# A change to a kernel

A Trainium2 kernel in raw Bass. Each change is traced through the code before it is run; then its result is given, and at the end why.

## The inputs

From the reference program:

~~~python
D_MODEL = 1024
BATCH = 1
SEQ = 256
DEPTH = 1
DEC_BATCH = 8
DEC_SEQ = 1
PAST_LEN = 2048
PAGE_SIZE = 128
D_CONV = D_MODEL
CONV_W = 3
N_RET_HEADS = 4
RET_DK = D_MODEL // N_RET_HEADS
RET_DV = 2 * RET_DK
RET_QK = N_RET_HEADS * RET_DK
RET_VDIM = N_RET_HEADS * RET_DV
RET_CHUNK = 128
ROPE_BASE = 10000.0
N_EXPERTS = 32
TOP_K = 4
D_FF = D_MODEL
SWIGLU_ALPHA = 1.702
SWIGLU_LIMIT = 7.0
EXPERT_BLOCK = 128
NORM_EPS = 1e-5
SPLIT_WIDTHS = (D_CONV, D_CONV, D_CONV, RET_QK, RET_QK, RET_VDIM, RET_VDIM, D_MODEL, D_MODEL)
N_IN_COLS = sum(SPLIT_WIDTHS)
kernel_name = "hybrid_conv_retention_moe_step"
_drawn_inputs = setup_inputs
def setup_inputs(seed: int = 0) -> dict:
    key = jax.random.key(seed)
    ks = jax.random.split(key, 20)
    f32 = jnp.float32
    nrm = lambda k, s, sc: jax.random.normal(k, s, f32) * sc
    return {
        "x_prompt": nrm(ks[0], (BATCH, SEQ, D_MODEL), 1.0),
        "x_sample": nrm(ks[1], (DEC_BATCH, DEC_SEQ, D_MODEL), 1.0),
        "state_conv": nrm(ks[2], (DEPTH, DEC_BATCH, CONV_W - 1, D_CONV), 0.5),
        "state_ret": nrm(ks[3], (DEPTH, DEC_BATCH, N_RET_HEADS, RET_DK, RET_DV), 0.1),
        "norm1": 1.0 + nrm(ks[4], (DEPTH, D_MODEL), 0.02),
        "w_in": nrm(ks[5], (DEPTH, D_MODEL, N_IN_COLS), D_MODEL ** -0.5),
        "conv_w": nrm(ks[6], (DEPTH, CONV_W, D_CONV), CONV_W ** -0.5),
        "w_a": nrm(ks[7], (DEPTH, D_CONV, D_MODEL), D_CONV ** -0.5),
        "w_b": nrm(ks[8], (DEPTH, RET_VDIM, D_MODEL), RET_VDIM ** -0.5),
        "w_o": nrm(ks[9], (DEPTH, D_MODEL, D_MODEL), D_MODEL ** -0.5),
        "norm2": 1.0 + nrm(ks[10], (DEPTH, D_MODEL), 0.02),
        "w_router": nrm(ks[11], (DEPTH, D_MODEL, N_EXPERTS), D_MODEL ** -0.5),
        "b_router": nrm(ks[12], (DEPTH, N_EXPERTS), 0.01),
        "w_e1": nrm(ks[13], (DEPTH, N_EXPERTS, D_MODEL, 2 * D_FF), D_MODEL ** -0.5),
        "b_e1": nrm(ks[14], (DEPTH, N_EXPERTS, 2 * D_FF), 0.02),
        "w_e2": nrm(ks[15], (DEPTH, N_EXPERTS, D_FF, D_MODEL), D_FF ** -0.5),
        "b_e2": nrm(ks[16], (DEPTH, N_EXPERTS, D_MODEL), 0.02),
        "norm_f": 1.0 + nrm(ks[17], (D_MODEL,), 0.02),
    }
def setup_inputs(seed=0):
    import zlib
    import numpy as np
    out = dict(_drawn_inputs(seed))
    spreads = {}
    factors = {'b_router': 2.813, 'b_e1': 5.501, 'b_e2': 6.277, 'norm_f': 2.87}
    for name, (base, spread) in spreads.items():
        noise = np.random.default_rng([zlib.crc32(name.encode()), seed]).standard_normal(out[name].shape)
        drawn = base * np.exp(spread * noise) if base else spread * noise
        out[name] = __import__('jax').numpy.asarray(drawn.astype(out[name].dtype))
    for name, factor in factors.items():
        out[name] = (out[name] * factor).astype(out[name].dtype)
    return out
~~~

## The kernel

This version passes the check below. Parts that the changes do not touch are left out, as marked.

~~~python
import concourse.bass as bass
from concourse import mybir
from contextlib import ExitStack
import numpy as np
F32 = mybir.dt.float32
BF16 = mybir.dt.bfloat16
I32 = mybir.dt.int32
ALU = mybir.AluOpType
ACT = mybir.ActivationFunctionType
AX = mybir.AxisListType
D = 1024
LP = 256
NS = 8
T = LP + NS
TT = 3
ROWS = (128, 128, NS)
KD = D // 128
H = 4
DK = D // H
DV = 2 * DK
NV = DV // 128
PAST = 2048
E = 32
TOP = 4
SLOTS = 64
PAIRS = E // 2
MAX_ROUNDS = -(-T // SLOTS)
ALPHA = 1.702
LIMIT = 7.0
EPS = 1e-5
PRIMED = 1
ADDS = 5
ADD_BANKS = (3, 6, 7, 4, 2)
TURN_BANKS = (5, 3)
LATE_BANKS = (0, 1)
Y_BANKS = (4, 2)
ADD_TILES = ((0, 0), (0, 1), (1, 0), (1, 1))
TILE_ORDER = (2, 0, 1)
SPLITS = ((0, 2, 0, D), (0, 0, 0, D), (1, 2, 0, D), (1, 0, 0, D),
          (0, 1, 0, D // 2), (0, 1, D // 2, D), (1, 1, 0, D // 2), (1, 1, D // 2, D))
RANKED = 4096.0
RING = 12
CH = 2048
MIXER_CHUNKS = 5 * RING
W1_CHUNKS = 4
W2_CHUNKS = W1_CHUNKS // 2
W1_KS, W2_FS = KD // W1_CHUNKS, KD // W2_CHUNKS
PAIR_CHUNKS = 2 * (W1_CHUNKS + W2_CHUNKS)
WIDE = W1_KS * 2 * D
SLOT_CHUNKS = WIDE // CH
RING_SLOTS = RING // SLOT_CHUNKS
WIDE_SLOTS = RING_SLOTS + 2
USES = 2 * PAIR_CHUNKS // WIDE_SLOTS
FIRST_ORDER = (0, 1, 2, 3, 6, 4, 5, 7, 8, 9, 10, 11)
COUNTED = PAIR_CHUNKS - 4
C_ID = 0
C_TRI = C_ID + 128
C_KDEC = C_TRI + 128
C_SLOT = C_KDEC + 2 * H
C_THR = C_SLOT + SLOTS
C_PICK = C_THR + MAX_ROUNDS
C_COS = C_PICK + E + 2
C_SIN, C_COSK, C_SINK = C_COS + T, C_COS + 2 * T, C_COS + 3 * T
C_MASK = C_COS + 4 * T
N_CONST = C_MASK + H * LP
TABLE_PARTS = (0, C_COS, C_MASK, N_CONST)
W_CB, W_CC, W_CH, W_Q, W_K, W_V, W_G, W_GA, W_GB = (0, 1024, 2048, 3072, 4096, 5120, 7168, 9216, 10240)
R_STATE, R_CONV, R_NORM, R_NORM2, N_PAR = 0, 2 * NS, 2 * NS + 3, 2 * NS + 4, 2 * NS + 5
def gamma(h):
    return 1.0 - 2.0 ** (-5 - h)
# ... lines 71 to 94 left out
def mixer_parts():
    def columns(name, row, c, last):
        return [(name, row + 512 * half, c, last) for half in range(2)]
    for g in range(2):
# ... lines 99 to 117 left out
def slot_of(half, n):
    return (PAIR_CHUNKS * half + n) % WIDE_SLOTS
def filling(two, half, n):
    return USES * two + (PAIR_CHUNKS * half + n) // WIDE_SLOTS + 1
def filling_alone(r, half, n, last):
    late = slot_of(half, n) >= WIDE_SLOTS // 2
    now = (PAIR_CHUNKS * half + n) // WIDE_SLOTS
    return (USES + (2 if late else 1)) * r + ((USES + now - (0 if late else 1)) if last else now + 1)
def laid_out_mixer(inputs):
    parts = [inputs[name][0, row:row + 512, c:c + 512].reshape(4, 128, 512).transpose(1, 0, 2)
             for name, row, c, _ in mixer_parts()]
    for n in range(2):
        parts[n] = parts[n].reshape(128, 4, 4, 128).transpose(0, 2, 1, 3).reshape(128, 4, 512)
    return np.ascontiguousarray(np.stack(parts)).reshape(MIXER_CHUNKS, 128, CH)
def laid_out_experts(inputs):
    w1 = np.asarray(inputs["w_e1"][0]).reshape(PAIRS, W1_CHUNKS, 2 * W1_KS, 128, 2 * D).transpose(0, 1, 3, 2, 4)
    w2 = np.asarray(inputs["w_e2"][0]).reshape(PAIRS, W2_CHUNKS, 2 * W2_FS, 128, D).transpose(0, 1, 3, 2, 4)
    out = np.empty((PAIRS, PAIR_CHUNKS // 2, 128, 2 * WIDE), np.float32)
    out[:, :W1_CHUNKS].reshape(w1.shape)[...] = w1
    out[:, W1_CHUNKS:].reshape(w2.shape)[...] = w2
    return out
def along_partitions(rows):
    return np.ascontiguousarray(rows.T.reshape(KD, 128, len(rows)).transpose(1, 0, 2))
def laid_out_rows(inputs):
    return along_partitions(np.concatenate((inputs["state_conv"][0].reshape(2 * NS, D), inputs["conv_w"][0],
                                            inputs["norm1"], inputs["norm2"])))
def laid_out_tail(inputs):
    p = np.arange(128)
    same_row = (p[:, None] % 32 == p[None, :] % 32).astype(np.float32)
    return np.concatenate([same_row, np.repeat(inputs["norm_f"].reshape(4, 256), 32, axis=0)], axis=1)
PROJ_BANKS = 3
RS_BANK, TURN_BANK, SUM_BANK = 3, 4, 5
DEFERRED = (0, 1, 2)
STEP_EVERY = 6.2
VALUES_TO_STEP = 18.0
CONV_ORDER = (("cc", 0), ("ch", 0), ("cc", 1), ("cb", 0), ("ch", 1))
def mixer_order():
    main = []
    def proj(name, work=3.6):
        main.extend([(("proj", name, j), work) for j in range(4)])
# ... lines 158 to 179 left out
    order, due, held, summed, ends = [], [], [], [], []
    now, last, n = 0.0, 0.0, 0
    values_at = {}
    for event, work in main:
        order.append(event)
        now += work
        if event[0] == "vs":
            values_at[event[1]] = now
        if work < 2.0:
            continue
        if ends:
            order.append(ends.pop(0))
        if summed:
            order.append(("step", summed[0]))
            if summed[0] % NS == NS - 1:
                ends += [(what, summed[0] // NS) for what in ("rsT", "sqr", "ss")]
            summed.pop()
        if held:
# ... lines 198 to 213 left out
    at = {e: i for i, e in enumerate(order)}
# ... lines 215 to 219 left out
def bank_plan(order):
    count, plan = [0] * 8, {}
    def use(name, bank):
        count[bank] += 1
        plan[name] = (bank, count[bank])
    use("x_sums", SUM_BANK)
    n = 0
    for event in order:
        what, *which = event
        if what in ("proj", "v"):
            use(event, n % PROJ_BANKS)
            n += 1
        elif what == "step" and which[0] % NS == 0:
            use(("rs", which[0] // NS), RS_BANK)
        elif what in ("rsT", "kt"):
            use(event, TURN_BANK)
        elif what in ("sc", "ss"):
            use(event, SUM_BANK)
        elif what in ("out", "st"):
            use((what, which[0], 0), 6)
            use((what, which[0], 1), 7)
        elif what == "ct":
            use(event, TURN_BANK)
    use(("wo", 2, 0), 4)
    for t in range(2):
        for c in range(2):
            use(("wo", t, c), 2 * t + c)
    use(("hT", 2, 0), 0)
    for n, (t, g) in enumerate([(0, 0), (0, 1), (1, 0), (1, 1)]):
        use(("hT", t, g), 5 + n % 3)
    use("logits", 1)
    use("last_logits", 6)
    use("rank", 2)
    use("count", 1)
    use(("st", 0, 0), 0)
    use(("st", 0, 1), 4)
    use(("kt", 1), 3)
    use(("st", 1, 0), 3)
    use(("st", 1, 1), 2)
    return plan, count
def build(nc, a, o):
    order = mixer_order()
    plan, uses = bank_plan(order)
    ctx = ExitStack()
    with ctx:
        def sb(name, shape, dt=F32):
            return ctx.enter_context(nc.sbuf_tensor(name, shape, dt))
        def sem(name):
            return ctx.enter_context(nc.semaphore(name))
# ... lines 269 to 280 left out
        arena = sb("arena", [128, 21700])
        def view(at, *dims):
            n = int(np.prod(dims))
            assert at + n <= 21700
            v = arena[:, at:at + n]
            if len(dims) == 2:
                v = v.rearrange("p (a b) -> p a b", a=dims[0])
            if len(dims) == 3:
                v = v.rearrange("p (a b c) -> p a b c", a=dims[0], b=dims[1])
            return v
# ... lines 291 to 306 left out
        st = v_sb
# ... lines 308 to 313 left out
        S = [view(17480 + 1024 * n, 2, DV) for n in range(3)]
        vb = [view(20552 + 512 * n, DV) for n in range(2)]
        cc = view(8704, 4, T)
        U = view(9760, 4, T + 2)
# ... lines 318 to 335 left out
        P = view(2048, TT * 2 * SLOTS // 2).bitcast(BF16).rearrange("p (t s) -> p t s", s=SLOTS)
# ... lines 337 to 365 left out
        psum = [ctx.enter_context(nc.psum_tensor(f"bank{n}", [128, 512], F32)) for n in range(8)]
# ... lines 367 to 371 left out
        def mask(h, n):
            return cst[:, C_MASK + h * LP:C_MASK + h * LP + n]
        v_kept_dram = nc.dram_tensor("v_kept", (len(DEFERRED), 128, 2, DV), F32, kind="Internal").ap()
        k_kept_dram = nc.dram_tensor("k_kept", (len(DEFERRED), 128, 2, DK), F32, kind="Internal").ap()
        v_dram = nc.dram_tensor("v_decode", (H, NS, DV), F32, kind="Internal").ap()
        chunk = [sem(f"chunk{n}") for n in range(RING)]
        slot_in = [chunk[SLOT_CHUNKS * n] for n in range(RING_SLOTS)] + [sem("rT_slot_in"), sem("merged_slot_in")]
        slot_base = [MIXER_CHUNKS // RING] * RING_SLOTS + [0, 0]
        chunk_used = sem("chunk_used")
        piece = [sem(f"piece{n}") for n in range(W2_FS - 1)]
        filled = [sem(f"filled{n}") for n in range(8)]
        emptied = [sem(f"emptied{n}") for n in range(8)]
        x_in = [sem(f"x_in{t}") for t in range(TT)]
        cst_in = [sem(f"cst_in{n}") for n in range(3)]
        par_in, router_in, router_ready, row0_out = sem("par_in"), sem("router_in"), sem("router_ready"), sem("row0_out")
        const_set = sem("const_set")
# ... lines 388 to 399 left out
        S_scaled, S_new, S_read = sem("S_scaled"), sem("S_new"), sem("S_read")
        rq_half, rq_ready, rq_used = sem("rq_half"), sem("rq_ready"), sem("rq_used")
        sq_ready, sq_half, sq_sum = sem("sq_ready"), sem("sq_half"), sem("sq_sum")
        rT_ready, ctok_out, merged_ready = sem("rT_ready"), sem("ctok_out"), sem("merged_ready")
        saved, kept_read = sem("saved"), sem("kept_read")
        kept_in = [sem(f"kept_in{h}") for h in DEFERRED]
        ktok_ready = sem("ktok_ready")
        kT_turned, late_ktok, late_state, late_read = sem("kT_turned"), sem("late_ktok"), sem("late_state"), sem("late_read")
        kept_out = sem("kept_out")
        prepared = sem("prepared")
        late_in = sem("late_in")
        sumsq2, mean2, root2 = sem("sumsq2"), sem("mean2"), sem("root2")
        part_ready, rest_ready, parts_zero = sem("part_ready"), sem("rest_ready"), sem("parts_zero")
        h_decode, xps_ready = sem("h_decode"), sem("xps_ready")
        xn2_ready, below_max, gate_exp = sem("xn2_ready"), sem("below_max"), sem("gate_exp")
# ... lines 415 to 423 left out
        combined, added, round_done = sem("combined"), sem("added"), sem("round_done")
# ... lines 425 to 430 left out
        def fill(pe, name):
            bank, n = plan[name]
            if n > 1:
                pe.wait_ge(emptied[bank], n - 1)
            return psum[bank]
        def fills(ins, name):
            ins.then_inc(filled[plan[name][0]], 1)
        def read(eng, name):
            bank, n = plan[name]
            eng.wait_ge(filled[bank], n)
            return psum[bank]
        def empties(ins, name):
            ins.then_inc(emptied[plan[name][0]], 1)
        def was_read(eng, name):
            bank, n = plan[name]
            eng.wait_ge(emptied[bank], n)
        def was_filled(eng, name):
            bank, n = plan[name]
            eng.wait_ge(filled[bank], n)
        def bank_of_logits(t):
            return "last_logits" if t == 1 else "logits"
        w_mixer, w_pairs = a["w_mixer"], a["w_pairs"]
        @block.sync
        def _(sp):
            def load_tables(n):
                c = slice(TABLE_PARTS[n], TABLE_PARTS[n + 1])
                sp.dma_start(cst[:, c], a["tables"][:, c]).then_inc(cst_in[n], 16)
            mixer = [last for *_, last in mixer_parts()]
            assert len(mixer) == MIXER_CHUNKS
            def slot_free(n):
                was_filled(sp, mixer[n])
            def load_raw(half):
                sp.dma_start(x_raw[:, 4 * half:4 * half + 4, :], a["x_turned"][:, 4 * half:4 * half + 4, :]).then_inc(raw_in[half], 16)
            def load_first(j, n):
                c = slice(512 * j, 512 * (j + 1))
                sp.dma_start(ring[:, n, c], w_mixer[n][:, c]).then_inc(first_w[j][n] if j < 3 else chunk[n], 16)
# ... lines 467 to 487 left out
            def used(it, n):
# ... lines 489 to 494 left out
                else:
# ... lines 496 to 498 left out
                    else:
                        sp.wait_ge(chunk_used, COUNTED * it + (2 * (W1_CHUNKS - 1) + (W2_CHUNKS - 1) * e + part + 1))
            def load_pair(it, pair, half, first=False, alone=False, last=False):
                def is_free(n):
                    if n >= WIDE_SLOTS:
                        used(it, n - WIDE_SLOTS)
                    elif not first:
                        used(it - 1, n + PAIR_CHUNKS - WIDE_SLOTS)
                    elif n < RING_SLOTS:
                        for part in range(SLOT_CHUNKS):
                            slot_free(MIXER_CHUNKS - RING + SLOT_CHUNKS * n + part)
                    elif n == RING_SLOTS:
                        was_filled(sp, ("proj", ("wb", 1), 3))
                    else:
                        was_filled(sp, ("wo", 1, 1))
                        was_filled(sp, "logits")
                        was_filled(sp, "last_logits")
                for n in FIRST_ORDER if first else range(PAIR_CHUNKS):
                    at = slot_of(half, n)
                    dst = slots[at]
                    src = w_pairs[bass.ds(pair, 1), n // 2].rearrange("o p n -> p (o n)")
                    mine = src[:, WIDE * (n % 2):WIDE * (n % 2 + 1)]
                    if last and n == PAIR_CHUNKS - 1:
                        is_free(n)
                        for f in range(W2_FS):
                            sp.dma_start(dst[:, D * f:D * (f + 1)], mine[:, D * f:D * (f + 1)])\
                                .then_inc(piece[f] if f < W2_FS - 1 else slot_in[at], 16)
                    elif first or alone or last:
                        is_free(n)
                        sp.dma_start(dst, mine).then_inc(slot_in[at], 16)
                    elif n % 2 == 0:
                        is_free(n + 1)
                        sp.dma_start(wide_slots[at // 2], src).then_inc(slot_in[at], 16)
            def load_rest(r):
                load_pair(r * PAIRS + 1, 1, 1, alone=True)
                with sp.Fori(1, PAIRS // 2 - 1) as two:
                    load_pair(r * PAIRS + two * 2, two * 2, 0)
                    load_pair(r * PAIRS + two * 2 + 1, two * 2 + 1, 1)
                load_pair(r * PAIRS + (PAIRS - 2), PAIRS - 2, 0)
                load_pair(r * PAIRS + (PAIRS - 1), PAIRS - 1, 1, last=True)
# ... lines 539 to 548 left out
            sp.dma_start(nfb, a["norm_f"].rearrange("(o n) -> o n", o=1).to_broadcast([128, D])).then_inc(tail_in, 16)
            sp.wait_ge(kept_read, 4)
            sp.wait_ge(late_read, 2 * rounds)
            for i, h in ((1, 1), (2, 2)):
# ... lines 553 to 563 left out
        def _(pool):
# ... lines 565 to 575 left out
            def load(n):
                h, b = divmod(n, NS)
                if n >= 3:
                    pool.wait_ge(S_out[n % 3], 16 * (n // 3))
                    pool.wait_ge(S_read, n - 2)
                pool.dma_start(S[n % 3], src[b, h].rearrange("(k p) v -> p k v", p=128)).then_inc(S_in[n % 3], 16)
            def load_v(n):
                h, b = divmod(n, NS)
                if b == 0:
                    pool.wait_ge(vs_out[h % 2], 64 * (h // 2 + 1))
                if n >= 2:
                    pool.wait_ge(S_new, n - 1)
                pool.dma_start(vb[n % 2], v_dram[h, b:b + 1, :].to_broadcast([128, DV])).then_inc(vb_in[n % 2], 16)
# ... lines 589 to 605 left out
            for n in range(3):
                pool.wait_ge(S_out[n], 16 * len(range(n, total, 3)))
            pool.wait_ge(rT_ready, H)
            was_filled(pool, ("ss", H - 1))
# ... lines 610 to 613 left out
            pool.wait_ge(prepared, 1)
            pool.wait_ge(saved, 32 * len(DEFERRED))
            pool.dma_start(v_kept[0], v_kept_dram[0]).then_inc(kept_in[0], 16)
            pool.dma_start(k_kept[0], k_kept_dram[0]).then_inc(kept_in[0], 16)
# ... lines 618 to 625 left out
            def rest(i):
                part, t, lo, hi = SPLITS[i]
                n = ROWS[t]
                pool.wait_ge(part_ready, i + 1)
                is_part = xp[:, t, part, lo:hi] if t < 2 else sample_part[0:n, part, :]
                if part == 0:
                    src, dst = xn2[t][0:n, lo:hi], xn2[t][0:n, lo:hi]
                else:
                    src, dst = xn2[t][0:n, lo:hi], xp[:, t, 2, lo:hi] if t < 2 else sample_part[0:n, 2, :]
                    pool.wait_ge(rest_ready, SPLITS.index((0, t, lo, hi)) + 1)
                pool.tensor_tensor(dst, src, is_part, ALU.subtract).then_inc(rest_ready, 1)
            for i in range(4):
                rest(i)
# ... lines 639 to 648 left out
            with pool.Fori(0, rounds) as r:
# ... lines 650 to 662 left out
                pool.wait_ge(round_done, r + 1)
            pool.wait_ge(added, ADDS * PAIRS * rounds + ADDS)
            pool.wait_ge(tail_in, 32)
            pool.tensor_tensor(y_gained, hx[:, 1, 512:D], nfb[:, 512:D], ALU.mult).then_inc(gained, 1)
        @block.scalar
        def _(ac):
# ... lines 669 to 678 left out
            for event in order:
# ... lines 680 to 739 left out
                elif what == "st":
                    for g in range(2):
                        use = ("st", h, g)
                        bank = read(ac, use)
                        if g == 0:
                            was_filled(ac, ("out", H - 2, 1))
                            ac.wait_ge(saved, 32 * len(DEFERRED))
                        empties(ac.activation(st[:, g, :], bank[:, :], ACT.Copy), use)
                    for g in range(2):
                        was_read(ac, ("st", h, g))
                    ac.dma_start(o["ret_prompt"][0, 0, h].rearrange("(k p) v -> p k v", p=128), st[:, :, :]).then_inc(st_out, 16)
                elif what == "sqr":
                    was_read(ac, ("rsT", h))
# ... lines 753 to 793 left out
            def norm2(t):
                n = ROWS[t]
                ac.activation(squares2[t][0:n, :], hx[0:n, t, :], ACT.Square, accum_out=stat[0:n, t:t + 1]).then_inc(sumsq2, 1)
                ac.wait_ge(mean2, TILE_ORDER.index(t) + 1)
                ac.activation(stat[:, 6 + t:7 + t], stat[:, 3 + t:4 + t], ACT.Sqrt).then_inc(root2, 1)
            def split(part, t, lo=0, hi=D):
                n = ROWS[t]
                if part == 0:
                    ac.wait_ge(xn2_ready, TILE_ORDER.index(t) + 1 + (1 if lo else 0))
                else:
                    ac.wait_ge(rest_ready, SPLITS.index((0, t, lo, hi)) + 1)
                dst = xp[:, t, part, lo:hi] if t < 2 else sample_part[0:n, part, :]
                ac.activation(dst, xn2[t][0:n, lo:hi], ACT.Copy).then_inc(part_ready, 1)
# ... lines 807 to 822 left out
            split(1, 0)
            ac.wait_ge(rest_ready, SPLITS.index((1, 2, 0, D)) + 1)
            ac.wait_ge(part_ready, SPLITS.index((1, 2, 0, D)) + 1)
            for part in range(3):
                ac.activation(xps[32 * part:32 * part + NS, :], sample_part[0:NS, part, :], ACT.Copy).then_inc(xps_ready, 1)
# ... lines 828 to 835 left out
            split(0, 1, D // 2, D)
            def low_half(g):
                ac.wait_ge(gathered, 2 * g + (1 + PRIMED))
                ac.activation(xgT[:, 0:4, :], psum[6][:, :].rearrange("p (k s) -> p k s", k=4), ACT.Copy).then_inc(xg_lo, 1)
            def state_half(i, g):
                ac.activation(st_kept[i][:, g, :], read(ac, ("st", DEFERRED[i], g))[:, :], ACT.Copy).then_inc(kept_read, 1)
            def ktok_half(i, t, bank):
                return ac.activation(k_kept[i][:, t, :], bank[:, DK * t:DK * (t + 1)], ACT.Copy,
                                     scale=cst[:, C_KDEC + 2 * i + t:C_KDEC + 2 * i + t + 1])
# ... lines 845 to 849 left out
            ac.activation(route[:, 3:6, :], route[:, 3:6, :], ACT.Exp).then_inc(gate_exp, 1)
            ac.wait_ge(kept_read, 2)
            ac.dma_start(o["ret_prompt"][0, 0, 0].rearrange("(k p) v -> p k v", p=128), st_kept[0]).then_inc(st_out, 16)
            split(1, 1, 0, D // 2)
            split(1, 1, D // 2, D)
            bank = read(ac, ("kt", 1))
            for t in range(2):
                ins = ktok_half(1, t, bank)
            empties(ins, ("kt", 1))
            ac.wait_ge(rest_ready, len(SPLITS))
            state_half(1, 0)
            state_half(1, 1)
            ac.wait_ge(rounds_ready, 1)
            rounds = ac.value_load(rounds_i[0:1, 0:1], min_val=1, max_val=MAX_ROUNDS)
            def expert_pair(r, pair, late=False):
                it = r * PAIRS + pair
                ac.wait_ge(pg_turned, it + (1 + PRIMED))
                ac.wait_ge(pad_zero, 1)
                ac.activation(pgT[:, 0:T], psum[TURN_BANKS[0]][:, 0:T], ACT.Copy).then_inc(pgT_ready, 1)
                for e in range(2):
                    ac.wait_ge(g_clip, 2 * it + e + 1)
                    ac.activation(sig[:, e, :], gcl[:, e, :], ACT.Sigmoid, scale=ALPHA).then_inc(sig_ready, 1)
                    if late and e == 1:
                        for g in range(2):
                            ac.wait_ge(late_state, 2 * r + g + 1)
                            ac.activation(st_kept[2][:, g, :], psum[LATE_BANKS[g]][:, :], ACT.Copy).then_inc(late_read, 1)
                    if e == 0:
                        low_half(it + 1)
                    ac.wait_ge(act_turned, 2 * it + e + 1)
                    ac.activation(actT[:, e, :], psum[TURN_BANKS[e]][:, :], ACT.Copy).then_inc(actT_ready, 1)
                    if late and e == 0:
                        ac.wait_ge(routed, 1)
                        ac.wait_ge(kT_turned, r + 1)
                        for t in range(2):
                            ktok_half(2, t, psum[LATE_BANKS[1]]).then_inc(late_ktok, 1)
                for e in range(2):
                    ac.wait_ge(down_done, 2 * it + e + 1)
                    ac.activation(ysb[SLOTS * e:SLOTS * (e + 1), 512:1024], psum[Y_BANKS[e]][64:128, :], ACT.Copy)\
                        .then_inc(y_hi_ready, 1)
            with ac.Fori(0, rounds) as r:
                expert_pair(r, 0)
                expert_pair(r, 1, late=True)
                with ac.Fori(2, PAIRS) as pair:
                    expert_pair(r, pair)
            ac.activation(stat[:, 13:14], stat[:, 12:13], ACT.Sqrt)
            ac.wait_ge(added, ADDS * PAIRS * rounds + 1)
            ac.activation(squares3[:, 4, 0:256], hs[:, :], ACT.Square, accum_out=stat[:, 4:5]).then_inc(hs_squared, 1)
            for n, (t, c) in enumerate(ADD_TILES):
                ac.wait_ge(added, ADDS * PAIRS * rounds + (n + 2))
                ac.activation(squares3[:, n, :], hx[:, t, 512 * c:512 * (c + 1)], ACT.Square,
                              accum_out=stat[:, n:n + 1]).then_inc(half_squared, 1)
# ... lines 901 to 918 left out
        def _(v):
# ... lines 920 to 923 left out
            def own(ins):
                steps[0] += 1
                ins.then_inc(dve, 1)
            def settle():
                v.wait_ge(dve, steps[0])
# ... lines 929 to 947 left out
            def mean_to(src, dst, out_sem):
                v.tensor_scalar(dst, src, 1.0 / D, EPS, ALU.mult, ALU.add).then_inc(out_sem, 1)
# ... lines 950 to 969 left out
            def normalize():
                v.wait_ge(xg_ready, KD)
                v.tensor_tensor(xnT[:, :, :], x_gained[:, :, :], rinv.rearrange("p (o t) -> p o t", o=1).to_broadcast([128, KD, T]),
                                ALU.mult).then_inc(xn_ready, 1)
                v.wait_ge(xn_ready, 1)
                v.tensor_copy(xsT[:, :, 0:NS], xnT[:, :, LP:T]).then_inc(xsT_ready, 1)
# ... lines 976 to 994 left out
            for event in order:
# ... lines 996 to 1059 left out
                    def tap(j, i):
                        return par[:, 4 * g + j, R_CONV + i:R_CONV + i + 1]
# ... lines 1062 to 1076 left out
                elif what == "proj":
# ... lines 1078 to 1097 left out
                    elif name == "ch":
                        bank = read(v, event)
                        was_read(v, ("proj", ("cc", g), j))
                        if (g, j) == (0, 0):
                            was_filled(v, ("out", H - 1, 1))
                            v.wait_ge(saved, 32 * len(DEFERRED))
                            own(v.memset(U[:, :, 0:2], 0.0))
                        if (g, j) == (1, 0):
# ... lines 1106 to 1124 left out
            def turned(t, g):
                n = ROWS[t]
                use = ("hT", t, g)
                k = 4 if t < 2 else KD
                empties(v.tensor_copy(hT[:, 4 * g:4 * g + k, 128 * t:128 * t + n],
                                      read(v, use)[:, 0:k * n].rearrange("p (k q) -> p k q", k=k)), use)
# ... lines 1131 to 1134 left out
            def wide(x):
                return x.to_broadcast([128, TT, E])
            def logits(t):
                n = ROWS[t]
                return v.scalar_tensor_tensor(L[0:n, t, :], psum[plan[bank_of_logits(t)][0]][0:n, E * t:E * (t + 1)],
                                              stat[0:n, 9 + t:10 + t], router_b[0:n, :], ALU.mult, ALU.add)
# ... lines 1141 to 1153 left out
            def scaled(t, lo, hi):
                n = ROWS[t]
                v.scalar_tensor_tensor(xn2[t][0:n, lo:hi], hx[0:n, t, lo:hi], stat[0:n, 9 + t:10 + t], n2b[0:n, lo:hi],
                                       ALU.mult, ALU.mult).then_inc(xn2_ready, 1)
# ... lines 1158 to 1208 left out
            def first_pair(n, t):
                return rg[:, n, t, 0:2].rearrange("p (e o) -> p e o", o=1).to_broadcast([128, 2, SLOTS])
            def hot(dst, t):
                return v.tensor_tensor(dst, slot_no.rearrange("p (o s) -> p o s", o=1).to_broadcast([128, 2, SLOTS]),
                                       first_pair(0, t), ALU.is_equal)
# ... lines 1214 to 1232 left out
            def high_half(g):
                v.wait_ge(gathered, 2 * g + (2 + PRIMED))
                v.tensor_copy(xgT[:, 4:8, :], psum[7][:, :].rearrange("p (k s) -> p k s", k=4)).then_inc(xg_hi, 1)
# ... lines 1236 to 1259 left out
            def per_slot(n):
                return rgc[:, n, :, :].rearrange("p t (e o) -> p (t e) o", o=1).to_broadcast([128, 2 * TT, SLOTS])
            def one_hots(g, it):
                v.wait_ge(cols_ready, g)
                v.wait_ge(gathered, 2 * g + PRIMED)
                v.tensor_tensor(P, slots, per_slot(0), ALU.is_equal).then_inc(P_ready, 1)
                v.wait_ge(P_ready, 2 * g + (1 + PRIMED))
                v.wait_ge(pg_turned, it + PRIMED)
                v.tensor_tensor(Pg, P, per_slot(1), ALU.mult).then_inc(P_ready, 1)
            def add_results(n):
                v.wait_ge(combined, ADDS * n + 1)
                v.tensor_tensor(hs[:, :], hs[:, :], psum[ADD_BANKS[0]][:, 0:256], ALU.add).then_inc(added, 1)
                for i, (t, c) in enumerate(ADD_TILES):
                    v.wait_ge(combined, ADDS * n + (i + 2))
                    v.tensor_tensor(hx[:, t, 512 * c:512 * (c + 1)], hx[:, t, 512 * c:512 * (c + 1)],
                                    psum[ADD_BANKS[i + 1]][:, :], ALU.add).then_inc(added, 1)
                v.wait_ge(added, ADDS * n + 2 * ADDS)
            def activate(it, e):
                v.wait_ge(up_done, 2 * it + (e + 1))
                v.tensor_scalar(gcl[:, e, :], psum[2 * e][:, :], LIMIT, None, ALU.min).then_inc(g_clip, 1)
                v.tensor_scalar(ucl[:, e, :], psum[2 * e + 1][:, :], LIMIT, -LIMIT, ALU.min, ALU.max).then_inc(u_clip, 1)
                v.wait_ge(g_clip, 2 * it + e + 1)
                v.wait_ge(u_clip, 2 * it + e + 1)
                v.scalar_tensor_tensor(ucl[:, e, :], ucl[:, e, :], 1.0, gcl[:, e, :], ALU.add, ALU.mult).then_inc(ug_ready, 1)
                v.wait_ge(ug_ready, 2 * it + e + 1)
                v.wait_ge(sig_ready, 2 * it + e + 1)
                v.tensor_tensor(acts[:, e, :], ucl[:, e, :], sig[:, e, :], ALU.mult).then_inc(act_ready, 1)
            def expert_pair(r, pair, first=False):
                it = r * PAIRS + pair
                if not first:
                    add_results(it - 1)
                activate(it, 0)
                one_hots(it + 1, it + 1)
                activate(it, 1)
                high_half(it + 1)
                for e in range(2):
                    v.wait_ge(down_done, 2 * it + e + 1)
                    v.tensor_copy(ysb[SLOTS * e:SLOTS * (e + 1), 0:512], psum[Y_BANKS[e]][0:64, :]).then_inc(y_ready, 1)
# ... lines 1298 to 1316 left out
        def _(pe):
# ... lines 1318 to 1320 left out
            def chunk_ready(n):
                pe.wait_ge(chunk[n % RING], 16 * (n // RING + 1))
            def weight(n, k):
                return ring[:, n % RING, 512 * k:512 * (k + 1)]
            first = {}
            def chunks_of(name, groups=1):
                if name not in first:
                    first[name] = at[0]
                    at[0] += 2 * groups
                return first[name]
            def project(event):
                _, name, j = event
                rhs, groups = {"wa": (aT, 1), "wb": (rT, 2)}.get(name[0], (xnT, 1))
                n = chunks_of(name, groups)
                bank = fill(pe, event)
                for k in range(KD * groups):
                    if j == 0 and k % 4 == 0:
                        chunk_ready(n + k // 4)
                    ins = pe.matmul(bank[:, 0:T], weight(n + k // 4, k % 4)[:, 128 * j:128 * (j + 1)], rhs[:, k, :],
                                    start=k == 0, stop=k == KD * groups - 1)
                fills(ins, event)
# ... lines 1342 to 1466 left out
            def out_product(t, c, ks=range(KD)):
                bank = fill(pe, ("wo", t, c)) if ks[0] == 0 else psum[plan["wo", t, c][0]]
                for k in ks:
                    ins = pe.matmul(bank[:, :], merged[:, k, 128 * t:128 * (t + 1)], weight(n + 2 * c + k // 4, k % 4),
                                    start=k == 0, stop=k == KD - 1)
                if ks[-1] == KD - 1:
                    fills(ins, ("wo", t, c))
            def turn(t, g):
                rows = ROWS[t]
                if t == 2:
                    pe.wait_ge(h_decode, 1)
                else:
                    was_read(pe, ("wo", t, g))
                bank = fill(pe, ("hT", t, g))
                for i in range(4 if t < 2 else KD):
                    k = 4 * g + i
                    ins = pe.transpose(bank[:, rows * i:rows * (i + 1)], hx[0:rows, t, 128 * k:128 * (k + 1)],
                                       ident[0:rows, 0:rows])
                fills(ins, ("hT", t, g))
            def route_logits(t, ks=range(KD)):
                if t == 1 and ks[0] == 0:
                    fill(pe, "last_logits")
                rows = ROWS[t]
                for g in range(2 if t < 2 else 1):
                    if 4 * g in ks:
                        was_read(pe, ("hT", t, g))
                for k in ks:
                    ins = pe.matmul(psum[plan[bank_of_logits(t)][0]][0:rows, E * t:E * (t + 1)], hT[:, k, 128 * t:128 * t + rows],
                                    router[:, k, :], start=k == 0, stop=k == KD - 1)
                return ins
            def final_states(i, first, last):
                pe.wait_ge(kept_in[i], 16 * (2, 3)[i])
                for step in range(first, last):
                    g, t = divmod(step, 2)
                    use = ("st", DEFERRED[i], g)
                    bank = fill(pe, use) if t == 0 else psum[plan[use][0]]
                    ins = pe.matmul(bank[:, :], k_kept[i][:, t, 128 * g:128 * (g + 1)], v_kept[i][:, t, :],
                                    start=t == 0, stop=t == 1)
                    if t == 1:
                        fills(ins, use)
            def turn_kept(i, bank):
                for t in range(2):
                    for half in range(2):
                        ins = pe.transpose(bank[:, DK * t + 128 * half:DK * t + 128 * (half + 1)],
                                           kT_kept[i][half][:, 128 * t:128 * (t + 1)], ident)
                return ins
# ... lines 1513 to 1542 left out
            fills(ins, "rank")
            bank = fill(pe, "count")
            for s in range(TT):
                ins = pe.matmul(bank[:, 0:E], ones_b[0:ROWS[s], :], sel_b[0:ROWS[s], s, :], start=s == 0, stop=s == TT - 1)
            fills(ins, "count")
            for b in (6, 7):
                pe.wait_ge(emptied[b], uses[b])
            pe.wait_ge(rest_ready, 4)
            pe.wait_ge(first_hot, 1)
            for half in range(2):
                outs = [(k, psum[6 + half][:, 128 * (k % 4):128 * (k % 4 + 1)]) for k in range(4 * half, 4 * half + 4)]
                for k, out in outs:
                    for part in range(3):
# ... lines 1556 to 1570 left out
            rounds = pe.value_load(rounds_at, min_val=1, max_val=MAX_ROUNDS)
            pe.wait_ge(kept_read, 2)
            pe.wait_ge(emptied[1], uses[1])
            def gather(g):
                pe.wait_ge(P_ready, 2 * g + (1 + PRIMED))
                pe.wait_ge(xg_lo, g + PRIMED)
                pe.wait_ge(xg_hi, g + PRIMED)
                for half in range(2):
                    for k in range(4 * half, 4 * half + 4):
                        out = psum[6 + half][:, 128 * (k % 4):128 * (k % 4 + 1)]
                        for t in range(2):
                            for part in range(3):
                                pe.matmul(out, xp[:, t, part, 128 * k:128 * (k + 1)], P[:, 2 * t:2 * t + 2, :],
                                          start=t == 0 and part == 0, stop=False)
                        ins = pe.matmul(out, xps[:, 128 * k:128 * (k + 1)], P[:, 4:6, :], start=False, stop=True)
                    ins.then_inc(gathered, 1)
            def combine(n):
                pe.wait_ge(y_ready, 2 * n + 2)
                pe.wait_ge(y_hi_ready, 2 * n + 2)
                for j in range(4):
                    ins = pe.matmul(psum[ADD_BANKS[0]][32 * j:32 * (j + 1), 0:256], pgT[:, LP:LP + 32],
                                    ysb[:, 256 * j:256 * (j + 1)], start=True, stop=True)
                ins.then_inc(combined, 1)
                for i, (t, c) in enumerate(ADD_TILES):
                    pe.matmul(psum[ADD_BANKS[i + 1]][:, :], pgT[:, 128 * t:128 * (t + 1)], ysb[:, 512 * c:512 * (c + 1)],
                              start=True, stop=True).then_inc(combined, 1)
            def expert_pair(r, pair, two, half, first=False, alone=False, last=False):
                it = r * PAIRS + pair
                g = it
                two = r * (PAIRS // 2) + two
                def slot_ready(n):
                    at = slot_of(half, n)
                    if n % 2 == 0:
                        pe.wait_ge(slot_in[at], 16 * filling(two, half, n) + 16 * slot_base[at])
                    elif first or alone or last:
                        pe.wait_ge(slot_in[at], 16 * filling_alone(r, half, n, last) + 16 * slot_base[at])
                def held(n, at):
                    return slots[slot_of(half, n)][:, at:at + 512]
                def first_layer(e, ks):
                    for k in ks:
                        if e == 0 and k in (0, 4):
                            pe.wait_ge(xg_hi if k else xg_lo, g + (1 + PRIMED))
                        n = W1_CHUNKS * e + k // W1_KS
                        if k >= 0 and k % W1_KS == 0:
                            slot_ready(n)
                        for q in range(2):
                            for side in range(2):
                                out = psum[2 * e + q][64 * side:64 * (side + 1), :]
                                c = D * q + 512 * side
                                if k < 0:
                                    pe.matmul(out, pick[:, e, :], bp[:, c:c + 512], start=True, stop=False)
                                else:
                                    ins = pe.matmul(out, xgT[:, k, 64 * e:64 * (e + 1)],
                                                    held(n, 2 * D * (k % W1_KS) + c), start=False, stop=k == KD - 1)
                        if k >= 0 and k % W1_KS == W1_KS - 1:
                            ins.then_inc(up_done if k == KD - 1 else chunk_used, 1)
                pe.wait_ge(pick_ready, g + 1)
                if first:
                    first_layer(0, range(-1, 4))
                    pe.wait_ge(kept_in[1], 48)
                    fills(turn_kept(1, fill(pe, ("kt", 1))), ("kt", 1))
                    first_layer(0, range(4, KD))
                    pe.wait_ge(added, ADDS * it + ADDS)
                    final_states(1, 0, 4)
                else:
                    first_layer(0, range(-1, 6))
                    combine(it - 1)
                    first_layer(0, range(6, KD))
                pe.wait_ge(P_ready, 2 * g + (2 + PRIMED))
                for t, n in enumerate(ROWS):
                    ins = pe.transpose(psum[TURN_BANKS[0]][:, 128 * t:128 * t + n],
                                       Pg[0:n, 2 * t:2 * t + 2, :].rearrange("p e s -> p (e s)"), ident[0:n, 0:n])
                ins.then_inc(pg_turned, 1)
                if first:
                    pe.wait_ge(kept_read, 4)
                    pe.wait_ge(rest_ready, len(SPLITS))
                pe.wait_ge(added, ADDS * it + ADDS)
                def turn_acts(e):
                    pe.wait_ge(act_ready, 2 * it + e + 1)
                    for k in range(4):
                        ins = pe.transpose(psum[TURN_BANKS[e]][:, 128 * k:128 * (k + 1)], acts[:, e, 128 * k:128 * (k + 1)], ident)
                    ins.then_inc(act_turned, 1)
                def second_layer(e, fs):
                    if fs[0] == 0:
                        for side in range(2):
                            ins = pe.matmul(psum[Y_BANKS[e]][64 * side:64 * (side + 1), :], pick[:, e, :],
                                            bp2[:, 512 * side:512 * (side + 1)], start=True, stop=False)
                        if e == 1:
                            ins.then_inc(pick_read, 1)
                        pe.wait_ge(actT_ready, 2 * it + (e + 1))
                    for f in fs:
                        n = 2 * W1_CHUNKS + W2_CHUNKS * e + f // W2_FS
                        if last and n == PAIR_CHUNKS - 1 and f < KD - 1:
                            pe.wait_ge(piece[f % W2_FS], 16 * r + 16)
                        elif f % W2_FS == 0 or last and f == KD - 1:
                            slot_ready(n)
                        lhs = actT[:, e, 128 * (f % 4) + 64 * (f // 4):128 * (f % 4) + 64 * (f // 4) + 64]
                        for side in range(2):
                            ins = pe.matmul(psum[Y_BANKS[e]][64 * side:64 * (side + 1), :], lhs,
                                            held(n, D * (f % W2_FS) + 512 * side), start=False, stop=f == KD - 1)
                        if f % W2_FS == W2_FS - 1:
                            ins.then_inc(down_done if f == KD - 1 else chunk_used, 1)
                first_layer(1, range(-1, 4))
                gather(g + 1)
                pe.wait_ge(pgT_ready, it + 1)
                turn_acts(0)
                if alone:
                    pe.wait_ge(kept_in[2], 48)
                    turn_kept(2, psum[LATE_BANKS[1]]).then_inc(kT_turned, 1)
                first_layer(1, range(4, KD))
                if alone:
                    pe.wait_ge(late_ktok, 2 * r + 2)
                    for g in range(2):
                        for t in range(2):
                            ins = pe.matmul(psum[LATE_BANKS[g]][:, :], k_kept[2][:, t, 128 * g:128 * (g + 1)],
                                            v_kept[2][:, t, :], start=t == 0, stop=t == 1)
                        ins.then_inc(late_state, 1)
# ... lines 1688 to 1705 left out
            pe.wait_ge(tail_in, 32)
            pe.matmul(psum[3][:, 0:1], same_row, stat[:, 4:5], start=True, stop=True).then_inc(hs_summed, 1)
INPUTS = ["x_prompt", "x_sample", "state_conv", "state_ret", "norm2",
          "w_router", "b_router", "b_e1", "b_e2", "norm_f"]
OUTPUTS = [("y_prompt", (1, LP, D)), ("y_sample", (NS, 1, D)), ("conv_prompt", (1, 1, 2, D)),
           ("ret_prompt", (1, 1, H, DK, DV)), ("conv_sample", (1, NS, 2, D)), ("ret_sample", (1, NS, H, DK, DV))]
def kernel(**inputs):
# ... lines 1713 to 1722 left out
    a = {n: nc.dram_tensor(f"in_{n}", x.shape, F32, kind="ExternalInput").ap() for n, x in arrays.items()}
    o = {n: nc.dram_tensor(f"out_{n}", s, F32, kind="ExternalOutput").ap() for n, s in OUTPUTS}
# ... lines 1725 to 1728 left out
~~~

## The check

Each version is built for the chip and then run in the instruction-level simulator with its race detector on. The run must end, and the outputs must be finite and agree with the reference within bounds. A version can fail by a data race, a semaphore race, a deadlock, NaN or inf, wrong values, a read of memory that it has not written, or a refusal by the build. The simulator fills memory that was never written with NaN and refuses most reads of bytes that still belong to an earlier tile. The race detector takes semaphore waits and drains, with what follows from them, as order. Queue order serves between TensorE's matmuls and transposes, except in the row-tile case below; on another engine it does not order a compute instruction's write after an earlier compute instruction's read, whatever the distance. It also counts as data races, when nothing orders them, two engines on one PSUM bank and 32-partition quadrant, reads included; two matmuls from different row tiles of one tiling mode into one bank and quadrant; and two Pool instructions in which different Q7 cores both read or both write the same 16 partitions, the cores being counted from each operand's start partition. A wait on an engine's compute instruction covers its earlier compute instructions. Most reads of SBUF or PSUM bytes last written under another tensor's name are refused, padding included.

## Change 1, to the kernel above

~~~diff
--- before.py
+++ after.py
@@ -187,7 +187,7 @@
             values_at[event[1]] = now
         if work < 2.0:
             continue
-        if ends:
+        if ends and not (ends[0][0] == "ss" and event[0] == "proj" and event[1][0] in ("q", "k") and event[2] == 2):
             order.append(ends.pop(0))
         if summed:
             order.append(("step", summed[0]))
@@ -232,14 +232,14 @@
         elif what == "step" and which[0] % NS == 0:
             use(("rs", which[0] // NS), RS_BANK)
         elif what in ("rsT", "kt"):
-            use(event, TURN_BANK)
+            use(event, TURN_BANK if event != ("kt", H - 1) else 7)
         elif what in ("sc", "ss"):
             use(event, SUM_BANK)
         elif what in ("out", "st"):
             use((what, which[0], 0), 6)
             use((what, which[0], 1), 7)
         elif what == "ct":
-            use(event, TURN_BANK)
+            use(event, 6)
     use(("wo", 2, 0), 4)
     for t in range(2):
         for c in range(2):
@@ -253,9 +253,9 @@
     use("count", 1)
     use(("st", 0, 0), 0)
     use(("st", 0, 1), 4)
-    use(("kt", 1), 3)
-    use(("st", 1, 0), 3)
-    use(("st", 1, 1), 2)
+    use(("kt", 1), 4)
+    use(("st", 1, 0), 6)
+    use(("st", 1, 1), 7)
     return plan, count
 def build(nc, a, o):
     order = mixer_order()
@@ -378,7 +378,7 @@
         slot_in = [chunk[SLOT_CHUNKS * n] for n in range(RING_SLOTS)] + [sem("rT_slot_in"), sem("merged_slot_in")]
         slot_base = [MIXER_CHUNKS // RING] * RING_SLOTS + [0, 0]
         chunk_used = sem("chunk_used")
-        piece = [sem(f"piece{n}") for n in range(W2_FS - 1)]
+        piece = [[sem(f"piece{c}_{n}") for n in range(W2_FS - 1)] for c in range(W2_CHUNKS)]
         filled = [sem(f"filled{n}") for n in range(8)]
         emptied = [sem(f"emptied{n}") for n in range(8)]
         x_in = [sem(f"x_in{t}") for t in range(TT)]
@@ -518,11 +518,12 @@
                     dst = slots[at]
                     src = w_pairs[bass.ds(pair, 1), n // 2].rearrange("o p n -> p (o n)")
                     mine = src[:, WIDE * (n % 2):WIDE * (n % 2 + 1)]
-                    if last and n == PAIR_CHUNKS - 1:
+                    if last and n >= PAIR_CHUNKS - W2_CHUNKS:
                         is_free(n)
+                        mine_in = piece[n - (PAIR_CHUNKS - W2_CHUNKS)]
                         for f in range(W2_FS):
                             sp.dma_start(dst[:, D * f:D * (f + 1)], mine[:, D * f:D * (f + 1)])\
-                                .then_inc(piece[f] if f < W2_FS - 1 else slot_in[at], 16)
+                                .then_inc(mine_in[f] if f < W2_FS - 1 else slot_in[at], 16)
                     elif first or alone or last:
                         is_free(n)
                         sp.dma_start(dst, mine).then_inc(slot_in[at], 16)
@@ -861,7 +862,7 @@
             state_half(1, 1)
             ac.wait_ge(rounds_ready, 1)
             rounds = ac.value_load(rounds_i[0:1, 0:1], min_val=1, max_val=MAX_ROUNDS)
-            def expert_pair(r, pair, late=False):
+            def expert_pair(r, pair, first=False, late=False):
                 it = r * PAIRS + pair
                 ac.wait_ge(pg_turned, it + (1 + PRIMED))
                 ac.wait_ge(pad_zero, 1)
@@ -873,10 +874,12 @@
                         for g in range(2):
                             ac.wait_ge(late_state, 2 * r + g + 1)
                             ac.activation(st_kept[2][:, g, :], psum[LATE_BANKS[g]][:, :], ACT.Copy).then_inc(late_read, 1)
-                    if e == 0:
+                    if e == 0 and not first:
                         low_half(it + 1)
                     ac.wait_ge(act_turned, 2 * it + e + 1)
                     ac.activation(actT[:, e, :], psum[TURN_BANKS[e]][:, :], ACT.Copy).then_inc(actT_ready, 1)
+                    if e == 0 and first:
+                        low_half(it + 1)
                     if late and e == 0:
                         ac.wait_ge(routed, 1)
                         ac.wait_ge(kT_turned, r + 1)
@@ -887,7 +890,7 @@
                     ac.activation(ysb[SLOTS * e:SLOTS * (e + 1), 512:1024], psum[Y_BANKS[e]][64:128, :], ACT.Copy)\
                         .then_inc(y_hi_ready, 1)
             with ac.Fori(0, rounds) as r:
-                expert_pair(r, 0)
+                expert_pair(r, 0, first=True)
                 expert_pair(r, 1, late=True)
                 with ac.Fori(2, PAIRS) as pair:
                     expert_pair(r, pair)
@@ -1546,7 +1549,7 @@
                 ins = pe.matmul(bank[:, 0:E], ones_b[0:ROWS[s], :], sel_b[0:ROWS[s], s, :], start=s == 0, stop=s == TT - 1)
             fills(ins, "count")
             for b in (6, 7):
-                pe.wait_ge(emptied[b], uses[b])
+                pe.wait_ge(emptied[b], uses[b] - 1)
             pe.wait_ge(rest_ready, 4)
             pe.wait_ge(first_hot, 1)
             for half in range(2):
@@ -1628,10 +1631,9 @@
                 if first:
                     first_layer(0, range(-1, 4))
                     pe.wait_ge(kept_in[1], 48)
+                    pe.wait_ge(added, ADDS * it + ADDS)
                     fills(turn_kept(1, fill(pe, ("kt", 1))), ("kt", 1))
                     first_layer(0, range(4, KD))
-                    pe.wait_ge(added, ADDS * it + ADDS)
-                    final_states(1, 0, 4)
                 else:
                     first_layer(0, range(-1, 6))
                     combine(it - 1)
@@ -1641,9 +1643,6 @@
                     ins = pe.transpose(psum[TURN_BANKS[0]][:, 128 * t:128 * t + n],
                                        Pg[0:n, 2 * t:2 * t + 2, :].rearrange("p e s -> p (e s)"), ident[0:n, 0:n])
                 ins.then_inc(pg_turned, 1)
-                if first:
-                    pe.wait_ge(kept_read, 4)
-                    pe.wait_ge(rest_ready, len(SPLITS))
                 pe.wait_ge(added, ADDS * it + ADDS)
                 def turn_acts(e):
                     pe.wait_ge(act_ready, 2 * it + e + 1)
@@ -1660,9 +1659,12 @@
                         pe.wait_ge(actT_ready, 2 * it + (e + 1))
                     for f in fs:
                         n = 2 * W1_CHUNKS + W2_CHUNKS * e + f // W2_FS
-                        if last and n == PAIR_CHUNKS - 1 and f < KD - 1:
-                            pe.wait_ge(piece[f % W2_FS], 16 * r + 16)
-                        elif f % W2_FS == 0 or last and f == KD - 1:
+                        if last and e == 1:
+                            if f % W2_FS < W2_FS - 1:
+                                pe.wait_ge(piece[f // W2_FS][f % W2_FS], 16 * r + 16)
+                            else:
+                                slot_ready(n)
+                        elif f % W2_FS == 0:
                             slot_ready(n)
                         lhs = actT[:, e, 128 * (f % 4) + 64 * (f // 4):128 * (f % 4) + 64 * (f // 4) + 64]
                         for side in range(2):
@@ -1671,13 +1673,20 @@
                         if f % W2_FS == W2_FS - 1:
                             ins.then_inc(down_done if f == KD - 1 else chunk_used, 1)
                 first_layer(1, range(-1, 4))
-                gather(g + 1)
+                if first:
+                    final_states(1, 0, 4)
+                else:
+                    gather(g + 1)
                 pe.wait_ge(pgT_ready, it + 1)
                 turn_acts(0)
                 if alone:
                     pe.wait_ge(kept_in[2], 48)
                     turn_kept(2, psum[LATE_BANKS[1]]).then_inc(kT_turned, 1)
                 first_layer(1, range(4, KD))
+                if first:
+                    pe.wait_ge(kept_read, 4)
+                    pe.wait_ge(rest_ready, len(SPLITS))
+                    gather(g + 1)
                 if alone:
                     pe.wait_ge(late_ktok, 2 * r + 2)
                     for g in range(2):
~~~

### Trace

1. Hunks, in order.
- `mixer_order`: the pop from `ends` is skipped when its head is "ss" and the event is tile 2 of a q or k projection.
- `bank_plan`: ("kt", 3) moves from bank 4 to 7, and "ct" from 4 to 6.
- `bank_plan` tail: ("kt", 1) moves from bank 3 to 4, ("st", 1, 0) from 3 to 6, and ("st", 1, 1) from 2 to 7.
- `piece` becomes 2 lists of 3 semaphores, and the last pair's chunks 10 and 11 are loaded in four pieces each.
- ScalarE `expert_pair`: gains `first`; there `low_half` comes after the first `actT` copy.
- TensorE preamble: `emptied[b], uses[b] - 1` for banks 6 and 7.
- TensorE first pair: the `added` wait goes ahead of the ("kt", 1) transposes, `final_states` moves after `first_layer(1, range(-1, 4))`, and `gather(g + 1)` moves after `first_layer(1, range(4, KD))` together with the `kept_read` and `rest_ready` waits.
- `second_layer`: piece waits for e == 1 of the last pair.

2. `ends` hunk. Does any event get lost? Only the pop is skipped, so the head stays in the list for a later event. A k projection has four tiles, of which only j == 2 is blocked. What follows the main loop is in the left-out part of `mixer_order`. The printed lines show a delay of "ss" and nothing else.

3. "ct" and ("kt", 3). `fill` and `read` take bank and count from `plan`, `empties` takes the bank, and `use` numbers each bank's users in event order. A move between banks thus renumbers both sides together. Banks 6 and 7 hold "out" and "st" in the same event order, each waiting on the previous use's `emptied`. The readers of "ct" and of the mixer's "kt" are left out; by their names they go through the same helpers, and nothing printed contradicts this.

4. Banks 6 and 7 in the preamble. Bank 6's tail is: hT(0,1), "last_logits", ("st", 1, 0). Bank 7's is: hT(1,0), ("st", 1, 1). The final user in each is the new one, filled later, so `uses[b] - 1` counts exactly the users before it. `state_half` gives its increment to `kept_read`, not to `emptied`, so a wait for `uses[b]` could never have been met. The -1 is right.

5. What, then, of the same property in bank 4? The tail of `plan` for bank 4 is now
`use(("wo", 2, 0), 4)`, `use(("st", 0, 1), 4)`, `use(("kt", 1), 4)`.
The four prompt "wo" tiles take banks 2t + c = 0..3, hT takes 0 and 5 to 7, and rank, count and logits take 2 and 1, so nothing falls between these three. Let ("wo", 2, 0) be use m. Then ("st", 0, 1) is m + 1 and ("kt", 1) is m + 2.

6. TensorE's wait. In the first pair it executes `fills(turn_kept(1, fill(pe, ("kt", 1))), ("kt", 1))`. `fill` runs `pe.wait_ge(emptied[bank], n - 1)` with n = m + 2, so it needs `emptied[4] >= m + 1`. That means every earlier use of bank 4 must have incremented it, ("st", 0, 1) included.

7. Who increments for ("st", 0, 1)? Its reader is
`ac.activation(st_kept[i][:, g, :], read(ac, ("st", DEFERRED[i], g))[:, :], ACT.Copy).then_inc(kept_read, 1)`.
The instruction's increment goes to `kept_read`. `state_half` returns nothing, so a caller cannot pass it to `empties`. The calls for i = 0 lie in the left-out lines 845 to 849. The printed `ac.wait_ge(kept_read, 2)` before the head 0 store, and `pe.wait_ge(kept_read, 2)` after the rounds load, show that head 0's release is carried by `kept_read`.

8. Could a surplus in `emptied[4]` cover the missing count? The other users of bank 4 are the rsT and kt turns, which pair one fill with one `empties`, and ("wo", 2, 0). A surplus would also make `fill` for ("st", 0, 1), which waits for m, pass before its bank was free. No printed line gives one. Inside the rounds, reads of bank 4 increment `added`, `y_ready` and `y_hi_ready`, never `emptied`. The count stays at m.

9. Was this latent before? ("kt", 1) was in bank 3, after the rs groups and ("wo", 1, 1), which are ordinary `emptied` users. ("st", 1, 0) followed it there, and `empties(ins, ("kt", 1))` released that. ("st", 1, 1) followed "rank" in bank 2. No `fill` ever followed a `state_half` user of the same bank. The change creates the first one.

10. Consequence at r = 0. TensorE has issued `first_layer(0, range(-1, 4))`, met `kept_in[1] >= 48` and `added >= 5` (primed, as `add_results` ends on ADDS * n + 2 * ADDS), and stands at `emptied[4] >= m + 1`. ScalarE stands at `read(ac, ("kt", 1))`, waiting on `filled[4]`, ahead of its rounds loop. VectorE's `activate(0, 0)` waits for `up_done >= 1`, which TensorE has not issued. SP's weight loads wait on `chunk_used`. Nothing can raise `emptied[4]`.

11. Remaining places, first pair order. Supposing that wait passed, `final_states(1, 0, 4)` writes banks 6 and 7 after TensorE met `xg_lo >= 2` and `xg_hi >= 2` in `first_layer(0, ...)`, so both gathered halves were read. `gather(1)` follows `kept_read >= 4`. ScalarE's moved `low_half(1)` follows act_turned 1, which TensorE gives before `gather(1)`, so no cycle arises. VectorE's `one_hots(1)` needs gathered 3 and pg_turned 2, both supplied.

12. Bank 4's later users: `second_layer(0)` writes it after `actT_ready`, behind ScalarE's ("kt", 1) copies in its program. Banks 2 and 3 no longer hold deferred state when `first_layer(1)` starts, which accounts for the earlier placement of the `kept_read` wait no longer being needed there.

13. Pieces. For chunks 10 and 11, f % 4 of 0, 1, 2 wait on their own semaphore at 16r + 16, and f % 4 == 3 waits on `slot_in[at]`, which still gets one 16 per chunk. The Trainium skill's DMA page says that only the full 16 means all data landed and advises one semaphore per in-flight slot; that is kept. These are three more semaphores out of the 256 on the core, of which some are reserved; the total is not printed.

14. Weighing. Steps 3, 4, 11, 12 and 13 leave no fault. Steps 5 to 8 give a wait that no printed instruction can meet, on every schedule, in the first trip of the rounds loop. The only doubt is the hidden lines 845 to 849, and `state_half` as printed leaves them no instruction to attach the count to. The forecast is a hang: TensorE at `fill(pe, ("kt", 1))`, with ScalarE waiting for that same fill.

Verdict before the run: it deadlocks (chance of passing: 7 in 100).

### Result

The version deadlocked.

~~~text
DeadlockException: Deadlock detected!
simulate(): machine quiescent with 17 timeline(s) still parked — deadlock:
  Core 0: PE waits for ACT, ACT waits for PE.
  The program has branches, so an instruction said to be still to come may never run.
  Core 0: PE is stuck at I-4566 (Matmult, kernel.py:1513): emptied4 (Sem133) is 6 and must be >= 7. ACT I-1553 (Activation, kernel.py:844) would add 1, but comes 1 instruction after I-1552, where ACT is stuck.
  Core 0: ACT is stuck at I-1552 (Activation, kernel.py:844): filled4 (Sem125) is 7 and must be
~~~

## Why change 1 failed

Another version passed the same check. Against the failing version:

~~~diff
--- before.py
+++ after.py
@@ -253,7 +253,7 @@
     use("count", 1)
     use(("st", 0, 0), 0)
     use(("st", 0, 1), 4)
-    use(("kt", 1), 4)
+    use(("kt", 1), 3)
     use(("st", 1, 0), 6)
     use(("st", 1, 1), 7)
     return plan, count
@@ -403,7 +403,6 @@
         rT_ready, ctok_out, merged_ready = sem("rT_ready"), sem("ctok_out"), sem("merged_ready")
         saved, kept_read = sem("saved"), sem("kept_read")
         kept_in = [sem(f"kept_in{h}") for h in DEFERRED]
-        ktok_ready = sem("ktok_ready")
         kT_turned, late_ktok, late_state, late_read = sem("kT_turned"), sem("late_ktok"), sem("late_state"), sem("late_read")
         kept_out = sem("kept_out")
         prepared = sem("prepared")
@@ -1672,6 +1671,8 @@
                                             held(n, D * (f % W2_FS) + 512 * side), start=False, stop=f == KD - 1)
                         if f % W2_FS == W2_FS - 1:
                             ins.then_inc(down_done if f == KD - 1 else chunk_used, 1)
+                if first:
+                    was_read(pe, ("kt", 1))
                 first_layer(1, range(-1, 4))
                 if first:
                     final_states(1, 0, 4)
~~~

`use(("kt", 1), 4)` puts that use right behind `use(("st", 0, 1), 4)` in bank 4. `fill` waits for `emptied[bank], n - 1`, so it needs a release from ("st", 0, 1). The only reader printed for that tile, `state_half`, increments `kept_read` and never `emptied[4]`.

The message fits: filled4 is 7, so ("st", 0, 1) is the seventh use and ("kt", 1) the eighth. emptied4 is 6 and must be 7. The increment the message names, ACT I-1553, is likely `empties(ins, ("kt", 1))`. It comes after I-1552, which needs the fill that TensorE cannot issue.

Hunk 1 cures this: in bank 3 the use before is ("wo", 1, 1), as in the first kernel. There ("st", 0, 1) was the last user of bank 4 through `fill`.

Hunk 3 supplies the order the move requires. `was_read(pe, ("kt", 1))` keeps `first_layer(1, ...)`, which writes bank 3, behind ScalarE's copies, and `final_states(1, 0, 4)` behind the writes of `k_kept[1]`. Hunk 3 alone would not end the deadlock.

The rule comes from the code, and the message confirms its numbers. A chip would hang too: the increment that the message names for the wait comes behind the very fill that is waiting.

The trace in hindsight. Steps 5 to 8 decided it; m is 6, so the wait is for 7, as the message says. Step 8 rested partly on left-out lines; the result settles that no surplus existed.

Step 12, "writes it after `actT_ready`", is false: the `bp2` matmuls write `Y_BANKS[0]` = 4 before that wait. The `kept_read` wait for 4 orders them, the call itself being left out.

Step 14, "Steps 3, 4, 11, 12 and 13 leave no fault", is false for 11: ("st", 1, 0) in bank 6 waits on "last_logits", no longer on ("kt", 1) as in bank 3. No printed wait then holds `final_states` behind ScalarE's writes of `k_kept[1]`. That race is not run, hidden by the deadlock; the passing version closes it with `was_read`.

To carry over. When a PSUM use moves to another bank in a counted plan, check that the bank's preceding user really increments that bank's `emptied`, and which data orders the old bank's wait also supplied.
